# A change to a kernel

A Trainium2 kernel in raw Bass. Each change is traced through the code before it is run; then its result is given, and at the end why.

## The inputs

From the reference program:

~~~python
D_MODEL = 1024
BATCH = 1
SEQ = 512
DEPTH = 1
CHUNK = 64
Q_BLOCK = 128
HEAD_DIM = 64
N_HEADS_SB = 8
N_HEADS_FOX = 8
D_SB = N_HEADS_SB * HEAD_DIM
D_FOX = N_HEADS_FOX * HEAD_DIM
N_BRANCH = 2
IN_SIZES = (D_SB, D_SB, D_SB, D_SB,
            D_FOX, D_FOX, D_FOX, D_FOX,
            N_HEADS_FOX,
            N_BRANCH * D_MODEL)
D_IN = sum(IN_SIZES)
EPS = 1e-6
NEG_BIG = -1e30
N_MEM = 256
MIX_WIDTH = D_MODEL
DA_WIDTH = MIX_WIDTH // 2
CV_WIDTH = MIX_WIDTH - DA_WIDTH
DA_HEADS = 4
DA_VDIM = DA_WIDTH // DA_HEADS
DA_QKDIM = DA_VDIM // 2
ROT_DIM = DA_QKDIM // 4
ROPE_THETA = 500000.0
CV_KERNEL = 31
X_HEADS = 4
X_HEAD_DIM = D_MODEL // X_HEADS
D_FF = 2816
FFN_KERNEL = 3
Q_COLS = DA_HEADS * 2 * DA_QKDIM
K_COLS = DA_HEADS * 2 * DA_QKDIM
V_COLS = DA_HEADS * DA_VDIM
CV_COLS = 2 * CV_WIDTH
IN_COLS = Q_COLS + K_COLS + V_COLS + CV_COLS
_drawn_inputs = setup_inputs
def setup_inputs(seed=0):
    out = dict(first_inputs(seed))
    for name, value in second_inputs(seed + 1).items():
        if name != "x":
            out[name + "_2"] = value
    return out
def setup_inputs(seed=0):
    import zlib
    import numpy as np
    out = dict(_drawn_inputs(seed))
    spreads = {}
    factors = {'norm_g': 5.564,
     'b_gate': 8.0,
     'norm_mix_g_2': 3.1,
     'lam_q1_2': 8.0,
     'lam_k1_2': 2.839,
     'subln_g_2': 5.929,
     'cv_dw_b_2': 3.525,
     'cv_ln_g_2': 6.006,
     'cv_ln_b_2': 6.723,
     'norm_cross_g_2': 8.0,
     'norm_mem_g_2': 8.0,
     'norm_ffn_g_2': 3.988,
     'norm_final_g_2': 2.855}
    for name, (base, spread) in spreads.items():
        noise = np.random.default_rng([zlib.crc32(name.encode()), seed]).standard_normal(out[name].shape)
        drawn = base * np.exp(spread * noise) if base else spread * noise
        out[name] = __import__('jax').numpy.asarray(drawn.astype(out[name].dtype))
    for name, factor in factors.items():
        out[name] = (out[name] * factor).astype(out[name].dtype)
    return out
~~~

## The kernel

This version passes the check below. Parts that the changes do not touch are left out, as marked.

~~~python
from contextlib import ExitStack
import numpy as np
import concourse.bass as bass
from concourse import mybir
F32 = mybir.dt.float32
F32R = mybir.dt.float32r
BF16 = mybir.dt.bfloat16
I32 = mybir.dt.int32
ALU = mybir.AluOpType
ACT = mybir.ActivationFunctionType
AX_X = mybir.AxisListType.X
P = 128
T = 512
D = 1024
KC = 8
M = 256
# ... lines 17 to 19 left out
U = 1024
# ... lines 21 to 78 left out
    def __init__(self, name, step=1):
        self.name, self.step, self.sem, self.n, self.value, self.counting = name, step, None, 0, {}, True
    def up(self, *key):
        self.n += self.step
        if self.counting:
            assert key not in self.value, (self.name, key)
            self.value[key] = self.n
        else:
            assert self.value[key] == self.n, (self.name, key)
        return self.sem, self.step
    def at(self, key):
        return self.value[key]
class Nothing:
    def then_inc(self, sem, n):
        return self
class Engine:
    def __init__(self, e=None):
        self.e, self.passed, self.none = e, {}, Nothing()
    def wait_ge(self, signal, *key):
        if self.e is None:
            return
        n = signal.at(key)
        if self.passed.get(signal.name, 0) < n:
            self.passed[signal.name] = n
            self.e.wait_ge(signal.sem, n)
    def mm(self, out, lhs, rhs, start, stop, skip=False):
        return self.none if self.e is None else self.e.matmul(out, lhs, rhs, start=start, stop=stop,
                                                              skip_group_check=skip)
    def turn(self, out, in_, ident):
        return self.none if self.e is None else self.e.transpose(out, in_, ident)
    def fn(self, out, in_, func, **kw):
        return self.none if self.e is None else self.e.activation(out, in_, func, **kw)
    def tt(self, out, a, b, op):
        return self.none if self.e is None else self.e.tensor_tensor(out, a, b, op)
    def stt(self, out, a, s, b, op0, op1):
        return self.none if self.e is None else self.e.scalar_tensor_tensor(out, a, s, b, op0, op1)
    def ts(self, out, a, s1, op0, s2=None, op1=None):
        if self.e is None:
            return self.none
        return self.e.tensor_scalar(out, a, s1, s2, op0) if op1 is None else self.e.tensor_scalar(out, a, s1, s2, op0, op1)
    def cp(self, out, in_):
        return self.none if self.e is None else self.e.tensor_copy(out, in_)
# ... lines 121 to 124 left out
    def zero(self, out):
        return self.none if self.e is None else self.e.memset(out, 0.0)
    def dma(self, out, in_):
        return self.none if self.e is None else self.e.dma_start(out, in_)
# ... lines 129 to 136 stand in the diff
    return [(br + "q", c), gate_unit(2 * m), (br + "k", c), (br + "z", c), gate_unit(2 * m + 1)]
def unit_order():
# ... lines 139 to 147 left out
    for i in range(4):
        u += [("oa", i), ("ob", i)]
# ... lines 150 to 160 stand in the diff
    u += [("wo2", f) for f in range(8)]
    u += [("cq", 0), ("cq", 1)]
    for h in range(4):
        u += [("ck", 2 * h), ("ck", 2 * h + 1), ("cv", h, 0), ("cv", h, 1)]
        u += [("cq", 2 * h), ("cq", 2 * h + 1)] if h else []
# ... lines 166 to 170 left out
UNITS = unit_order()
PLACE = {u: j for j, u in enumerate(UNITS)}
N_ADA = 16
RING = 4
OFF = [0, 512, 896, 1152]
# ... lines 176 to 181 left out
def build(nc, args):
    units, gate_w, par, con, msk, xin, memin, posin, lamin, out = args
    kept = nc.dram_tensor("kept", (16, P, T), F32, kind="Internal").ap()
    off = [16512]
    def at(name, shape, dt, offset=None):
        nb = int(np.prod(shape[1:])) * (2 if dt == BF16 else 4)
        if offset is None:
            offset = off[0]
            off[0] += (nb + 31) // 32 * 32
        assert offset + nb <= 229344, (name, offset + nb)
        return nc.alloc_sbuf_tensor_at(name, list(shape), dt, offset=offset)
    RAW = [at(f"raw{i}", [P, U], F32) for i in range(RING)]
    WH = [at(f"wh{i}", [P, U], F32R) for i in range(RING)]
    WL = [at(f"wl{i}", [P, U], F32R) for i in range(RING)]
    HH = at("hh", [P, KC, T], F32R)
    HL = at("hl", [P, KC, T], F32R)
    TM = [at(f"tm{i}", [P, T], F32) for i in range(7)]
# ... lines 199 to 207 left out
    SQh = [at(f"sqh{i}", [P, T], F32R) for i in range(2)]
    SQl = [at(f"sql{i}", [P, T], F32R) for i in range(2)]
    GE = [at(f"ge{i}", [P, T], F32, sq0 + o) for i, o in enumerate((0, 4096, 6144))]
    base = off[0]
    X = at("x", [P, KC, T], F32)
    a1 = off[0]
    off[0] = base
# ... lines 215 to 239 left out
    off[0] = a1
    RB = at("rb", [P, T], F32)
    b2 = off[0]
# ... lines 243 to 252 stand in the diff
    V2l = at("v2l", [P, 4, T], F32R)
    dq0 = off[0]
# ... lines 255 to 259 left out
    YF = at("yf", [P, 4, T], F32)
    ATh = at("ath", [P, 4, 256], F32R)
    ATl = at("atl", [P, 4, 256], F32R)
    RT = [at(f"rt{i}", [P, T], F32) for i in range(2)]
    RTh = at("rth", [P, T], F32R)
# ... lines 265 to 272 stand in the diff
    Ol = at("ol", [P, KC, T], F32R, dq0)
    MTh = at("mth", [P, KC, M], F32R, v20)
    MTl = at("mtl", [P, KC, M], F32R, v20 + 8192)
    off[0] = yf0
# ... lines 277 to 283 left out
    off[0] = b2
# ... lines 285 to 288 left out
    PS = [nc.alloc_psum_tensor(f"ps{i}", [P, T], F32) for i in range(8)]
    signals = []
    def sig(name, step=1):
        signals.append(Signal(name, step))
        return signals[-1]
    l_raw = [sig(f"l_raw{i}", 16) for i in range(RING)]
    l_par, l_x, l_xb, l_cont, l_con, l_msk, l_x2, l_mem, l_pos, l_lam, l_out = (
        sig(n, 16) for n in ("l_par", "l_x", "l_xb", "l_cont", "l_con", "l_msk", "l_x2", "l_mem", "l_pos", "l_lam", "l_out"))
# ... lines 297 to 299 left out
    s_wh, s_wl, s_unit = sig("s_wh"), sig("s_wl"), sig("s_unit")
    s_sq, s_sqha, s_sqhd, s_sqlp, s_sqld, s_sum = (
        sig(n) for n in ("s_sq", "s_sqha", "s_sqhd", "s_sqlp", "s_sqld", "s_sum"))
    s_root, s_sqrt, s_spread = sig("s_root"), sig("s_sqrt"), sig("s_spread")
    s_conr, s_mk, s_mod, s_modp, s_modc, s_gain = (
        sig(n) for n in ("s_conr", "s_mk", "s_mod", "s_modp", "s_modc", "s_gain"))
    s_ht, s_hh, s_hl = sig("s_ht"), sig("s_hh"), sig("s_hl")
    s_vh, s_vl, s_qh, s_ql, s_kh, s_kl, s_sz = (
        sig(n) for n in ("s_vh", "s_vl", "s_qh", "s_ql", "s_kh", "s_kl", "s_sz"))
    s_z, s_relu, s_abs, s_exp, s_ln, s_sp, s_sph, s_spl = (
        sig(n) for n in ("s_z", "s_relu", "s_abs", "s_exp", "s_ln", "s_sp", "s_sph", "s_spl"))
    s_cum, s_ew, s_ewh, s_ewl, s_pv, s_gy, s_yh, s_yl = (
        sig(n) for n in ("s_cum", "s_ew", "s_ewh", "s_ewl", "s_pv", "s_gy", "s_yh", "s_yl"))
    s_fz, s_fd, s_fa, s_fp = sig("s_fz"), sig("s_fd"), sig("s_fa"), sig("s_fp")
    s_max, s_bias, s_pe, s_rc, s_pn, s_dn = (
        sig(n) for n in ("s_max", "s_bias", "s_pe", "s_rc", "s_pn", "s_dn"))
    s_turn, s_pth, s_ptl = sig("s_turn"), sig("s_pth"), sig("s_ptl")
# ... lines 317 to 324 stand in the diff
        sig(n) for n in ("s_lnp", "s_lnd", "s_lny", "s_lna", "s_ych", "s_ycl", "s_sub", "s_ydh", "s_ydl"))
    s_mt, s_mth, s_mtl, s_mx, s_mxh, s_mxl = (
        sig(n) for n in ("s_mt", "s_mth", "s_mtl", "s_mx", "s_mxh", "s_mxl"))
    s_ckh, s_ckl, s_cvh, s_cvl, s_cqx, s_cqh, s_cql, s_cn, s_cv, s_oh, s_ol = (
        sig(n) for n in ("s_ckh", "s_ckl", "s_cvh", "s_cvl", "s_cqx", "s_cqh", "s_cql", "s_cn", "s_cv", "s_oh", "s_ol"))
    s_cbz, s_cb, s_c0, s_c1, s_c2, s_silu, s_zz, s_zh, s_zl, s_xf = (
        sig(n) for n in ("s_cbz", "s_cb", "s_c0", "s_c1", "s_c2", "s_silu", "s_zz", "s_zh", "s_zl", "s_xf"))
# ... lines 332 to 337 left out
    def pcol(name, j=0, rows=P):
        return par_sb[0:rows, POFF[name] + j:POFF[name] + j + 1]
# ... lines 340 to 346 left out
    def mg(tiles, k):
        return tiles[0][:, k, :] if k < 4 else tiles[1][:, k - 4, :]
    def tensor_program(pe):
        bank = [None] * 8
        def take(b):
            if bank[b]:
                pe.wait_ge(bank[b][0], *bank[b][1])
            bank[b] = None
        def chunks(name, b, ks, first, last, xh, xl, hs, ls, n=T):
# ... lines 356 to 359 left out
            for k in ks:
# ... lines 361 to 366 left out
                end = pe.mm(PS[b][:, 0:n], WL[s][:, w], xh(k), False, last and k == ks[-1])
            if last:
                end.then_inc(*s_unit.up(name))
        def half(name, part, b, xh, xl, hs, ls, n=T, nk=8):
            ks = range(nk // 2) if part == 0 else range(nk // 2, nk)
            chunks(name, b, ks, part == 0, part == 1, xh, xl, hs, ls, n)
        def hhalf(gen, name, part, b):
            half(name, part, b, lambda k: HH[:, k, :], lambda k: HL[:, k, :],
                 lambda k: (s_hh, gen, k), lambda k: (s_hl, gen, k))
        def hproj(gen, name, b):
            hhalf(gen, name, 0, b)
            hhalf(gen, name, 1, b)
        def sums(key, b, ones, p, hs, ls, first, last, n=T):
            pe.wait_ge(hs, *key)
            pe.mm(PS[b][:, 0:n], con_r(ones), SQh[p][:, 0:n], first, False)
            pe.wait_ge(ls, *key)
            pe.mm(PS[b][:, 0:n], con_r(ones), SQl[p][:, 0:n], False, last).then_inc(*s_sum.up(*key))
# ... lines 384 to 402 left out
        bank[7] = (s_root, ("x", "mult"))
        spread("x", 7, TM[2])
        bank[7] = (s_root, ("x", "out"))
# ... lines 406 to 553 left out
        def pv_b(h):
# ... lines 555 to 558 left out
            for j in range(4):
# ... lines 560 to 563 left out
                last = pe.mm(PS[b][:, 128 * j:T], vl, PTh[:, j, 128 * j:T], False, j == 3)
# ... lines 565 to 581 left out
        def oproj(name, br, b0, yh, yl):
            s = PLACE[name] % RING
            for g in range(2):
                take(b0 + g)
                pe.wait_ge(s_wh, name)
                for k in range(4):
# ... lines 588 to 593 left out
                    last = pe.mm(PS[b0 + g][:, :], WL[s][:, w], yh[:, k, :], False, k == 3)
            last.then_inc(*s_unit.up(name))
        for u in range(4):
# ... lines 597 to 600 left out
            oproj(("ob", u), "b", b0 + 2, VAh, VAl)
# ... lines 602 to 608 stand in the diff
                    sums((gen + "2", f), 6, "o1024", 1, s_sqhd, s_sqld, f == 0, f == 7)
            for f in range(KC):
                b = banks[f % len(banks)]
                if f < lead:
                    chunks((nm, f), b, end, False, True, xh, xl, hs, ls)
                else:
                    half((nm, f), 0, b, xh, xl, hs, ls)
                    half((nm, f), 1, b, xh, xl, hs, ls)
                bank[b] = (s_x, (gen, f))
                if f == 1:
                    take(7)
                    if both:
                        take(6)
                if f:
# ... lines 623 to 634 stand in the diff
        spread("m2", 6, TM[3])
        bank[6] = (s_root, ("m2", "out"))
# ... lines 637 to 645 left out
        def dproj(h, step):
            b, nm = 0, ("dq", "dk")[step // 3]
            if step % 3 < 2:
                hhalf("m", (nm, h), step % 3, b)
                return
            pe.wait_ge(s_rl, nm, h)
            pe.wait_ge(s_rx, nm, h, 1)
            pe.mm(PS[b][:, :], con_r("rot"), RTh[:, :], True, False)
            pe.mm(PS[b][:, :], con_r("rot"), RTl[:, :], False, True).then_inc(*s_rot.up(nm, h))
            bank[b] = (s_rx, (nm, h, 2))
        def cw(j, q, part):
            s = PLACE["cw", j, q] % RING
# ... lines 658 to 672 stand in the diff
                    bank[1] = (s_ac, (j,))
        def qk_d(n):
            h, i = n // 4, n % 4
            p, m = h % 2, 128 * (i + 1)
            pe.wait_ge(s_dl, "dq", h)
            pe.wait_ge(s_dl, "dk", h)
# ... lines 679 to 691 left out
        def pv_d(s):
            h, q, js = s // 2, s % 2, 2 * (s % 2) + 2
            take(7)
            pe.wait_ge(s_ptl, "d", 2 * s)
            pe.wait_ge(s_ptl, "d", 2 * s + 1)
            for j in range(js):
                o = max(0, 128 * j - 256 * q)
                vh, vl = (x[:, j, h * 128:(h + 1) * 128] for x in (V2h, V2l))
                pe.wait_ge(s_vl, "d", j)
                pe.mm(PS[7][:, o:256], vh, ATh[:, j, o:256], j == 0, False)
                pe.mm(PS[7][:, o:256], vh, ATl[:, j, o:256], False, False)
                last = pe.mm(PS[7][:, o:256], vl, ATh[:, j, o:256], False, j == js - 1)
            last.then_inc(*s_pv.up("d", s))
            bank[7] = (s_yf, (s,))
# ... lines 706 to 731 stand in the diff
        conv(1)
        dproj(0, 2)
# ... lines 734 to 746 stand in the diff
            h, step = d_step(n)
            if step is not None:
                dproj(h, step)
            if n < 14:
# ... lines 751 to 784 stand in the diff
                take(6)
                for k in range(KC):
# ... lines 787 to 789 left out
                    last = pe.mm(PS[6][:, 0:M], con_r("o1024"), MTl[:, k, :], False, k == 7)
                last.then_inc(*s_sum.up("mem"))
            if f == 4:
# ... lines 793 to 800 stand in the diff
        bank[0], bank[1] = (s_cqx, (0,)), (s_cqx, (1,))
        mt = (lambda k: MTh[:, k, :], lambda k: MTl[:, k, :], lambda k: (s_mxh, k), lambda k: (s_mxl, k))
        def cstep(h, step):
# ... lines 804 to 808 left out
            elif step == 4:
                for u in range(2):
                    s = PLACE["cv", h, u] % RING
                    for m in range(2):
                        if u == 0:
                            take(m)
                        for kk in range(4):
# ... lines 816 to 820 left out
                            last = pe.mm(PS[m][:, 0:256], MTl[:, k, m * 128:(m + 1) * 128], WH[s][:, w], False, k == 7)
# ... lines 822 to 831 left out
        def qk_c(h):
            p = h % 2
            for i in range(4):
                b = 2 + i
                take(b)
                for g in range(2):
# ... lines 838 to 843 left out
                    last = pe.mm(PS[b][:, 0:M], ol, CKh[p][:, g, :], False, g == 1)
# ... lines 845 to 850 left out
        def pv_c(h):
            p = h % 2
            for g in range(2):
                b = 6 + g
                take(b)
                for m in range(2):
# ... lines 857 to 862 left out
                    last = pe.mm(PS[b][:, :], vl, CPh[:, m, :], False, m == 1)
                last.then_inc(*s_pv.up("c", h, g))
                bank[b] = (s_ol, (2 * h + g,))
        for step in range(5):
            cstep(0, step)
        qk_c(0)
        for h in range(4):
# ... lines 870 to 873 left out
            if h < 3:
                for step in range(3, 9):
                    cstep(h + 1, step)
# ... lines 877 to 883 stand in the diff
        def down(g, gen=None):
            nk = min(8, 22 - 8 * g)
            zz = [(8 * g + k) % NZ for k in range(nk)]
            for f in range(KC):
# ... lines 888 to 891 left out
                bank[b] = (s_x, ("o" if gen else g, f))
                if gen and f == 1:
                    take(7)
                if gen and f:
# ... lines 896 to 902 stand in the diff
        for g, (n0, n1) in enumerate(((0, 9), (9, 17), (17, 22))):
# ... lines 904 to 907 left out
        bank[7] = (s_root, ("o", "mult"))
# ... lines 909 to 911 left out
    def ncol(norm, m=4):
        return nrm[:, N_COL[norm]:N_COL[norm] + m]
# ... lines 914 to 928 left out
        return (br, c) if c < 4 else ("b", 0)
# ... lines 930 to 936 stand in the diff
        return ("b", 2 * c - 3, 0) if c >= 2 else ("a", 2 * c + 5, 0)
# ... lines 938 to 941 left out
    def scalar_program(act):
        def hi(name):
            j = PLACE[name]
            if j >= N_ADA + RING:
                act.wait_ge(s_unit, UNITS[j - RING])
            act.wait_ge(l_raw[j % RING], j)
            act.fn(WH[j % RING][:, :], RAW[j % RING][:, :], ACT.Copy).then_inc(*s_wh.up(name))
        def refill(name):
            if PLACE[name] + RING < len(UNITS):
                hi(UNITS[PLACE[name] + RING])
        def root(norm, cols):
            act.wait_ge(s_root, norm, "prod" if norm == "m2" else "col")
            act.fn(cols, cols, ACT.Sqrt, bias=eps).then_inc(*s_sqrt.up(norm))
        def square(t, key, src, **kw):
            act.fn(t, src, ACT.Square, **kw).then_inc(*s_sq.up(*key))
# ... lines 957 to 973 left out
        def vproj(br, nm, dh):
            for u in range(4):
                if u == 3:
                    for t in range(4):
# ... lines 978 to 981 left out
                        if br == "d":
                            act.wait_ge(s_root, "m2", "cols")
                            act.fn(dh[:, t, :], PS[2 + t][:, :], ACT.Copy,
                                   scale=sm[:, 64 + t:65 + t]).then_inc(*s_vh.up(br, t))
# ... lines 986 to 1130 left out
        for j in range(4):
            if j:
                refill(("u", j))
                refill(("u", 4 + j))
            act.wait_ge(s_ux, j, 1)
# ... lines 1136 to 1148 stand in the diff
            if step % 3 != 1:
                return
            refill((nm, h))
            act.wait_ge(s_unit, (nm, h))
            n = d_order.index((nm, h))
            if n:
                act.wait_ge(s_rot, *d_order[n - 1])
            act.fn(RTh[:, :], PS[b][:, :], ACT.Copy).then_inc(*s_rh.up(nm, h))
        def qk_d(n):
            m = 128 * (n % 4 + 1)
            for c in range(2):
                t = TM[n % 3] if c else TM[3 + n % 2]
                act.wait_ge(s_cp, 3)
# ... lines 1162 to 1168 left out
        def join_d(n):
            m, t1 = 128 * (n % 4 + 1), TM[3 + n % 2]
            act.wait_ge(s_rc, "d", n, 0)
            act.fn(t1[:, 0:m], t1[:, 0:m], ACT.Copy, scale=scol(2 * n, 3)).then_inc(*s_pn.up("d", n))
# ... lines 1173 to 1179 left out
        def pv_d(s):
            h, q = s // 2, s % 2
            act.wait_ge(s_xn, 7)
# ... lines 1183 to 1204 stand in the diff
            h, step = d_step(n)
            if step is not None:
                dproj(h, step)
            if n < 14:
# ... lines 1209 to 1238 stand in the diff
            refill(("wo2", f))
            if f >= 2:
                act.wait_ge(s_sqld, "c", f - 2)
# ... lines 1242 to 1325 left out
        def conv(f, n, t):
            act.wait_ge(s_cb, f)
            if n >= 3:
                act.wait_ge(s_zl, n - 3)
            else:
                act.wait_ge(s_sqld, "f", 7)
                act.wait_ge(s_spread, "f")
            act.fn(t[:, :], CB[(2 * n + (f >= 22)) % 4][:, 2:2 + T], ACT.Copy,
                   scale=pcol("ffn_dw_w_2", 88 + f)).then_inc(*s_c0.up(f))
# ... lines 1335 to 1356 left out
    def vector_program(dve):
        def split_low(l, src, h, key, s_l):
            dve.tt(l, src, f32(h), ALU.subtract).then_inc(*s_l.up(*key))
        def root_cols(norm, b, t, key, m=4):
# ... lines 1361 to 1375 left out
        def square_parts(key, t, p):
            dve.wait_ge(s_sq, *key)
            dve.cp(SQh[p][:, :], t).then_inc(*s_sqhd.up(*key))
            dve.wait_ge(s_sqhd, *key)
            dve.tt(SQl[p][:, :], t, f32(SQh[p][:, :]), ALU.subtract).then_inc(*s_sqld.up(*key))
# ... lines 1381 to 1618 left out
        for f in range(KC):
# ... lines 1620 to 1627 left out
            if f:
                dve.wait_ge(s_sum, "m2", f - 1)
# ... lines 1630 to 1636 left out
        dve.wait_ge(s_root, "m", "cols")
        dve.tt(rc2, ncol("m"), ncol("m"), ALU.mult).then_inc(*s_root.up("m2", "sq"))
        dve.wait_ge(s_root, "m2", "sq")
        dve.tt(rc2, rc2, ncol("m2"), ALU.mult).then_inc(*s_root.up("m2", "prod"))
        dve.wait_ge(s_sqrt, "m2")
        dve.recip(rc2, rc2).then_inc(*s_root.up("m2", "inv"))
        dve.wait_ge(s_root, "m2", "inv")
        dve.tt(rc2, rc2, ncol("m"), ALU.mult).then_inc(*s_root.up("m2", "cols"))
        diag("m", TM[4], rc2, "m2")
# ... lines 1646 to 1658 stand in the diff
            dve.wait_ge(s_unit, ("u", j))
            dve.tt(t1, PS[b0][:, :], RB[:, :], ALU.mult).then_inc(*s_ux.up(j, 0))
            dve.wait_ge(s_unit, ("u", 4 + j))
# ... lines 1662 to 1672 stand in the diff
            dh, dl = ((DQh, DQl), (DKh, DKl))[step // 3]
            p = h % 2
            if step % 3 == 1:
                dve.wait_ge(s_rh, nm, h)
                split_low(RTl[:, :], PS[b][:, :], RTh[:, :], (nm, h), s_rl)
                dve.wait_ge(s_tab, "st")
                dve.tt(TM[5][:, :], PS[b][:, :], CT[:, :], ALU.mult).then_inc(*s_rx.up(nm, h, 1))
            if step % 3 == 2:
                dve.wait_ge(s_rot, nm, h)
                dve.tt(TM[6][:, :], PS[b][:, :], STb[:, :], ALU.mult).then_inc(*s_rx.up(nm, h, 2))
                dve.wait_ge(s_rx, nm, h, 2)
                dve.tt(TM[6][:, :], TM[6][:, :], TM[5][:, :], ALU.add).then_inc(*s_rx.up(nm, h, 3))
                dve.wait_ge(s_rx, nm, h, 3)
                if h >= 2:
                    dve.wait_ge(s_z, "d", 4 * h - 5, 1)
                dve.cp(dh[p][:, :], TM[6][:, :]).then_inc(*s_dh.up(nm, h))
                dve.wait_ge(s_dh, nm, h)
# ... lines 1690 to 1693 left out
        def join_d(n):
            m, t1, t2 = 128 * (n % 4 + 1), TM[3 + n % 2], TM[n % 3]
# ... lines 1696 to 1698 left out
            dve.ts(scol(2 * n + 1, 3), scol(2 * n + 1, 3), sm[:, 24:25], ALU.mult).then_inc(*s_rc.up("d", n, 2))
            dve.wait_ge(s_pn, "d", n)
            dve.wait_ge(s_rc, "d", n, 2)
            dve.stt(t2[:, 0:m], t2[:, 0:m], scol(2 * n + 1, 3), t1[:, 0:m], ALU.mult, ALU.add).then_inc(*s_dn.up(n))
        def turn_d(n):
            i, o = n % 4, 128 * (n % 2)
# ... lines 1705 to 1720 stand in the diff
        def sub_high(h):
            dve.wait_ge(s_sub, h)
# ... lines 1723 to 1744 stand in the diff
        for n in range(16):
            h, step = d_step(n)
            if step is not None:
                dproj(h, step)
# ... lines 1749 to 1751 left out
            if step in (1, 4):
# ... lines 1753 to 1791 stand in the diff
            dve.tt(X[:, f, :], PS[b][:, :], X[:, f, :], ALU.add).then_inc(*s_x.up(gen, f))
        def memory(f):
# ... lines 1794 to 1798 left out
            if f in (5, 6):
                for k in range(4 * f - 20, 4 * f - 16):
# ... lines 1801 to 1805 left out
                    dve.wait_ge(s_root, "mem", "out")
# ... lines 1807 to 1825 left out
        def cq(f):
# ... lines 1827 to 1888 left out
        def conv(f, n, t):
            q = fed.index(f)
            b, cb = 2 * (n % 2) + (f >= 22), CB[q % 4]
            dve.wait_ge(s_unit, ("up", f))
            dve.wait_ge(s_root, "f", "out")
            if q >= 4:
                dve.wait_ge(s_c0, fed[q - 4])
            dve.tt(cb[:, 2:2 + T], PS[b][:, :], RB[:, :], ALU.mult).then_inc(*s_cb.up(f))
            dve.wait_ge(s_cb, f)
            dve.wait_ge(s_cbz, q % 4)
            dve.wait_ge(s_c0, f)
            dve.stt(t, cb[:, 1:1 + T], pcol("ffn_dw_w_2", 44 + f), t, ALU.mult, ALU.add).then_inc(*s_c1.up(f))
            dve.wait_ge(s_c1, f)
            dve.stt(t, cb[:, 0:T], pcol("ffn_dw_w_2", f), t, ALU.mult, ALU.add).then_inc(*s_c2.up(f))
# ... lines 1903 to 1930 left out
    def pool_program(pool):
        def low(name):
# ... lines 1933 to 1937 left out
            for o in range(0, U, 256):
                w = slice(o, o + 256)
                last = pool.tt(WL[j % RING][:, w], RAW[j % RING][:, w], f32(WH[j % RING][:, w]), ALU.subtract)
            last.then_inc(*s_wl.up(name))
        def refill(name):
            if PLACE[name] + RING < len(UNITS):
                low(UNITS[PLACE[name] + RING])
        def parts(l, src, h, key, s_l):
            pool.tt(l, src, f32(h), ALU.subtract).then_inc(*s_l.up(*key))
        for k in range(KC):
            pool.wait_ge(s_sqha, "x", k)
            if k >= 2:
                pool.wait_ge(s_sum, "x", k - 2)
# ... lines 1951 to 1955 left out
        pool.zero(f32(FT[:, :])).then_inc(*s_fz.up(0))
        for name in UNITS[PLACE["ak", 0] + 1:PLACE["oa", 0]]:
            refill(name)
        for u in range(4):
            refill(("oa", u))
            refill(("ob", u))
            for f in (2 * u, 2 * u + 1):
                pool.wait_ge(s_mh, f)
                pool.wait_ge(s_pv, "b", 7)
                parts(mg((VBl, MG2l), f), TM[2 * (f % 3)][:, :], mg((VBh, MG2h), f), (f,), s_ml)
        for f in range(KC):
            refill(("wo", f))
# ... lines 1968 to 1988 stand in the diff
            if f in (1, 2):
# ... lines 1990 to 1993 left out
            if f in (5, 6):
                pool.wait_ge(s_sum, "mem")
# ... lines 1996 to 2002 left out
        pool.wait_ge(s_sum, "f", 7)
        for i in range(4):
            pool.zero(CB[i][:, 0:2]).then_inc(*s_cbz.up(i))
# ... lines 2006 to 2110 left out
        elif k in ("aq", "ak", "az", "bq", "bk", "bz"):
            o = {"aq": 0, "ak": 512, "az": 1536, "bq": 2048, "bk": 2560, "bz": 3584}[k]
            b = cols(win, o + 128 * u[1])
        elif k in ("av", "bv"):
# ... lines 2115 to 2119 left out
        elif k in ("oa", "ob"):
# ... lines 2121 to 2165 left out
def kernel(**inputs):
# ... lines 2167 to 2182 left out
    args = [nc.dram_tensor(n, a.shape, mybir.dt.from_np(a.dtype), kind="ExternalInput").ap()
            for n, a in arrays.items()]
    args.append(nc.dram_tensor("out", (D, T), F32, kind="ExternalOutput").ap())
# ... lines 2186 to 2188 left out
~~~

## The check

Each version is built for the chip and then run in the instruction-level simulator with its race detector on. The run must end, and the outputs must be finite and agree with the reference within bounds. A version can fail by a data race, a semaphore race, a deadlock, NaN or inf, wrong values, a read of memory that it has not written, or a refusal by the build. The simulator fills memory that was never written with NaN and refuses most reads of bytes that still belong to an earlier tile.

## Change 1, to the kernel above

~~~diff
--- before.py
+++ after.py
@@ -129,8 +129,10 @@
 def f32(ap):
     return ap.bitcast(F32)
 D_STEP = {0: (1, 3), 1: (1, 4), 2: (2, 0), 3: (2, 1), 4: (2, 3), 5: (2, 4), 6: (3, 0), 7: (3, 1), 8: (3, 3), 9: (3, 4)}
-CW_HALVES = (2, 2, 1, 2, 1, 2, 1, 2, 1, 2, 3, 3, 2, 2, 0, 0)
-assert sum(CW_HALVES) == 26
+CW_HALVES = (2, 1, 1, 1, 1, 1, 1, 1, 1, 1, 1, 0, 0, 0, 0, 0)
+CW_BEFORE = 4
+TAP_STEPS = (3, 3, 3, 3, 3, 3, 2, 2, 0, 0, 0, 0, 0, 0, 0, 0)
+assert CW_BEFORE + sum(CW_HALVES) == 16
 def gate_unit(n):
     return "g", 8 * (n % 2) + n // 2
 def beside(br, c, m):
@@ -150,11 +152,11 @@
     u += [("wo", f) for f in range(8)]
     u += [("u", 4 * x + j) for j in range(4) for x in range(2)]
     u += [("dv", i) for i in range(4)]
-    u += [("dq", 0), ("cw", 0, 0), ("dk", 0), ("cw", 0, 1), ("dq", 1), ("cw", 0, 2)]
-    done = 6
+    u += [("dq", 0), ("cw", 2, 0), ("dk", 0), ("dq", 1), ("cw", 2, 1)]
+    done = CW_BEFORE
     for n in range(16):
         step = D_STEP.get(n, (0, 0))
-        more = [("cw", x // 8, x // 2 % 4) for x in range(done, done + CW_HALVES[n]) if x % 2]
+        more = [("cw", 2 + x // 8, x // 2 % 4) for x in range(done, done + CW_HALVES[n]) if x % 2]
         done += CW_HALVES[n]
         u += [(("dq", "dk")[step[1] // 3], step[0])] if step[1] in (1, 4) else []
         u += more
@@ -243,10 +245,15 @@
     CT = at("ct", [P, T], F32)
     STb = at("stb", [P, T], F32)
     cp0 = off[0]
-    CPAh = at("cpah", [P, 4, T + 30], F32R)
+    CPF = at("cpf", [P, 2, T + 30], F32)
+    ac0 = off[0]
+    off[0] += 4096
     cp1 = off[0]
-    CPAl = at("cpal", [P, 4, T + 30], F32R)
-    AC = at("ac", [P, 4, T], F32, cp0)
+    CPAh = at("cpah", [P, 2, T + 30], F32R)
+    cp2 = off[0]
+    CPAl = at("cpal", [P, 2, T + 30], F32R)
+    o_ac, o_yc = (ac0, ac0 + 2048, cp1, cp1 + 2176), (cp0, cp0 + 2176, cp2, cp2 + 2176)
+    AC = [at(f"ac{j}", [P, T], F32, o_ac[j]) for j in range(4)]
     LM = at("lm", [P, 384], F32, cp0 + 6912)
     v20 = off[0]
     V2h = at("v2h", [P, 4, T], F32R)
@@ -265,8 +272,8 @@
     RTl = at("rtl", [P, T], F32R)
     YDh = at("ydh", [P, 4, T], F32R, dq0)
     YDl = at("ydl", [P, 4, T], F32R, yf0)
-    YCh = at("ych", [P, 4, T], F32R, cp1)
-    YCl = at("ycl", [P, 4, T], F32R, cp0)
+    YCh = [at(f"ych{j}", [P, T], F32R, o_yc[j]) for j in range(4)]
+    YCl = [at(f"ycl{j}", [P, T], F32R, o_ac[j]) for j in range(4)]
     off[0] = b2
     Oh = at("oh", [P, KC, T], F32R)
     CPh = at("cph", [P, 2, T], F32R)
@@ -317,8 +324,8 @@
     s_gl, s_sg, s_gp, s_gs, s_mh, s_ml, s_x = (
         sig(n) for n in ("s_gl", "s_sg", "s_gp", "s_gs", "s_mh", "s_ml", "s_x"))
     s_fm, s_tab, s_taba, s_taa, s_xn = sig("s_fm"), sig("s_tab"), sig("s_taba"), sig("s_taa"), sig("s_xn")
-    s_ux, s_us, s_cp, s_cph, s_cpl, s_pad, s_ac = (
-        sig(n) for n in ("s_ux", "s_us", "s_cp", "s_cph", "s_cpl", "s_pad", "s_ac"))
+    s_ux, s_us, s_cp, s_cph, s_cpl, s_pad, s_tap, s_ac = (
+        sig(n) for n in ("s_ux", "s_us", "s_cp", "s_cph", "s_cpl", "s_pad", "s_tap", "s_ac"))
     s_rh, s_rl, s_rx, s_rot, s_dh, s_dl, s_yf = (
         sig(n) for n in ("s_rh", "s_rl", "s_rx", "s_rot", "s_dh", "s_dl", "s_yf"))
     s_lnp, s_lnd, s_lny, s_lna, s_ych, s_ycl, s_sub, s_ydh, s_ydl = (
@@ -602,7 +609,7 @@
             for g in range(2):
                 for x in range(2):
                     bank[b0 + 2 * x + g] = (s_gp, (2 * u + g, x))
-        def out_proj(nm, gen, banks, xh, xl, hs, ls, lead=0, end=None, both=False, hook=None):
+        def out_proj(nm, gen, banks, xh, xl, hs, ls, following, lead=0, end=None, both=False, hook=None):
             def add(f):
                 sums((gen, f), 7, "o1024", 0 if both else f % 2, s_sqhd, s_sqld, f == 0, f == 7)
                 if both:
@@ -623,12 +630,13 @@
                     add(f - 1)
                     if hook:
                         hook(f)
+            following()
             add(7)
             bank[7] = (s_root, (gen, "mult"))
         out_proj("wo", "m", (0, 1, 2), lambda k: mg((VBh, MG2h), k), lambda k: mg((VBl, MG2l), k),
-                 lambda k: (s_mh, k), lambda k: (s_ml, k), both=True)
+                 lambda k: (s_mh, k), lambda k: (s_ml, k), lambda: hhalf("m", ("u", 0), 0, 0), both=True)
         bank[6] = (s_root, ("m2", "mult"))
-        hproj("m", ("u", 0), 0)
+        hhalf("m", ("u", 0), 1, 0)
         hproj("m", ("u", 4), 1)
         spread("m", 7, TM[4])
         bank[7] = (s_root, ("m", "out"))
@@ -658,15 +666,15 @@
             if part == 0:
                 if q == 0:
                     take(1)
-                    pe.wait_ge(s_pad, 1)
+                    pe.wait_ge(s_pad, 2)
                     pe.wait_ge(s_cpl, j)
                 pe.wait_ge(s_wh, ("cw", j, q))
             for x in TAPS[q][4 * part:4 * part + 4]:
                 w = slice(128 * (x % 8), 128 * (x % 8) + 128)
-                pe.mm(PS[1][:, :], WH[s][:, w], CPAh[:, j, x:x + T], x == 0, False)
-                pe.mm(PS[1][:, :], WH[s][:, w], CPAl[:, j, x:x + T], False, False)
+                pe.mm(PS[1][:, :], WH[s][:, w], CPAh[:, j - 2, x:x + T], x == 0, False)
+                pe.mm(PS[1][:, :], WH[s][:, w], CPAl[:, j - 2, x:x + T], False, False)
                 pe.wait_ge(s_wl, ("cw", j, q))
-                last = pe.mm(PS[1][:, :], WL[s][:, w], CPAh[:, j, x:x + T], False, x == 30)
+                last = pe.mm(PS[1][:, :], WL[s][:, w], CPAh[:, j - 2, x:x + T], False, x == 30)
             if part == 1:
                 last.then_inc(*s_unit.up(("cw", j, q)))
                 if q == 3:
@@ -706,26 +714,26 @@
         def ln_mean(j):
             if j == 0:
                 take(0)
-            sums(("ln", j), 0, "o512", j % 2, s_sqhd, s_sqld, j == 0, j == 3)
+            sums(("ln", j), 0, "o512", sq_place("ln", j), s_sqhd, s_sqld, j == 0, j == 3)
             bank[0] = (s_lnd, (3,))
-        def ln_square():
-            take(1)
-            for j in range(4):
-                sums(("lv", j), 1, "o512", j % 2, s_sqhd, s_sqld, j == 0, j == 3)
+        def ln_square(j):
+            if j == 0:
+                take(1)
+            sums(("lv", j), 1, "o512", sq_place("lv", j), s_sqhd, s_sqld, j == 0, j == 3)
             bank[1] = (s_root, ("lv", "mult"))
         def sub_sum(h):
             take(7)
-            sums(("sub", h), 7, "o128", h % 2, s_sqhd, s_sqld, True, True)
+            sums(("sub", h), 7, "o128", sq_place("sub", h), s_sqhd, s_sqld, True, True)
             bank[7] = (s_root, (("sub", h), "mult"))
         def sub_out(h):
             spread(("sub", h), 7, RT[0])
             bank[7] = (s_sub, (h,))
         def wo2(f, ks, first):
             chunks(("wo2", f), 2 + f, ks, first, False, *yd)
-        yd = (lambda k: mg((YDh, YCh), k), lambda k: mg((YDl, YCl), k),
+        yd = (lambda k: YDh[:, k, :] if k < 4 else YCh[k - 4][:, :], lambda k: YDl[:, k, :] if k < 4 else YCl[k - 4][:, :],
               lambda k: (s_ydh, k) if k < 4 else (s_ych, k - 4), lambda k: (s_ydl, k) if k < 4 else (s_ycl, k - 4))
         def conv(x):
-            cw(x // 8, x // 2 % 4, x % 2)
+            cw(2 + x // 8, x // 2 % 4, x % 2)
         dproj(0, 0)
         dproj(0, 1)
         conv(0)
@@ -734,13 +742,11 @@
         dproj(0, 3)
         dproj(0, 4)
         conv(2)
-        conv(3)
         dproj(0, 5)
         dproj(1, 0)
         dproj(1, 1)
         qk_d(0)
-        conv(4)
-        conv(5)
+        conv(3)
         dproj(1, 2)
         qk_d(1)
         for n in range(16):
@@ -751,34 +757,32 @@
                 qk_d(n + 2)
             if n and n % 2 == 0:
                 pv_d(n // 2 - 1)
-            x0, x1 = cw_done(n), cw_done(n + 1)
-            for x in range(x0, min(x0 + 2, x1)):
+            for x in range(cw_done(n), cw_done(n + 1)):
                 conv(x)
             turn_d(n)
-            for x in range(x0 + 2, x1):
-                conv(x)
             if step in (1, 4):
                 dproj(h, step + 1)
             if n in (5, 9, 13):
-                sub_sum(n // 4 - 1 if n != 5 else 0)
-                sub_out(n // 4 - 1 if n != 5 else 0)
-            if n == 10:
-                ln_mean(0)
-                ln_mean(1)
-            if n == 11:
-                ln_mean(2)
-            if n == 14:
-                ln_mean(3)
-                for f in range(3):
-                    wo2(f, (0, 1, 2), True)
-                ln_square()
+                sub_sum(n // 4 - 1)
+            if n in (7, 11, 15):
+                sub_out(n // 4 - 1)
+            if n in (10, 11, 12):
+                for j in {10: (0, 1), 11: (2,), 12: (3,)}[n]:
+                    ln_mean(j)
+            if n in (14, 15):
+                ln_square(2 * n - 28)
+                ln_square(2 * n - 27)
         pv_d(7)
+        for f in range(3):
+            wo2(f, (0, 1), True)
         spread("lv", 0, RT[1])
         bank[0] = (s_lny, (3,))
+        for f in range(3):
+            wo2(f, (2,), False)
         sub_sum(3)
         for f in range(3):
             wo2(f, (4, 5, 6, 7), False)
-            if f == 0:
+            if f == 1:
                 sub_out(3)
         def mem_sums(f):
             if f == 3:
@@ -793,8 +797,8 @@
                 bank[6] = (s_root, ("mem", "mult"))
                 spread("mem", 6, TM[6], n=M)
                 bank[6] = (s_root, ("mem", "out"))
-        out_proj("wo2", "c", (2, 3, 4, 5), *yd, lead=3, end=(3,), hook=mem_sums)
-        hproj("c", ("cq", 0), 0)
+        out_proj("wo2", "c", (2, 3, 4, 5), *yd, lambda: hhalf("c", ("cq", 0), 0, 0), lead=3, end=(3,), hook=mem_sums)
+        hhalf("c", ("cq", 0), 1, 0)
         hproj("c", ("cq", 1), 1)
         spread("c", 7, TM[5])
         bank[7] = (s_root, ("c", "out"))
@@ -877,7 +881,7 @@
                 qk_c(h + 1)
             pv_c(h)
         out_proj("co", "f", (0, 1, 2), lambda k: Oh[:, k, :], lambda k: Ol[:, k, :],
-                 lambda k: (s_oh, k), lambda k: (s_ol, k))
+                 lambda k: (s_oh, k), lambda k: (s_ol, k), lambda: hhalf("f", ("up", 0), 0, 0))
         def up(f, b):
             hproj("f", ("up", f), b)
             bank[b] = (s_cb, (f,))
@@ -896,7 +900,9 @@
                     sums(("o", f - 1), 7, "o1024", (f - 1) % 2, s_sqhd, s_sqld, f == 1, False)
             if gen:
                 sums(("o", 7), 7, "o1024", 1, s_sqhd, s_sqld, False, True)
-        for f, b in ((0, 0), (22, 1), (1, 2), (23, 3)):
+        hhalf("f", ("up", 0), 1, 0)
+        bank[0] = (s_cb, (0,))
+        for f, b in ((22, 1), (1, 2), (23, 3)):
             up(f, b)
         spread("f", 7, TM[5])
         bank[7] = (s_root, ("f", "out"))
@@ -930,7 +936,11 @@
     def d_step(n):
         return D_STEP.get(n, (0, None))
     def cw_done(n):
-        return 6 + sum(CW_HALVES[:n])
+        return CW_BEFORE + sum(CW_HALVES[:n])
+    sq_order = ([("sub", 0), ("sub", 1)] + [("ln", j) for j in range(4)] + [("sub", 2)] + [("lv", j) for j in range(4)] +
+                [("sub", 3)])
+    def sq_place(*key):
+        return sq_order.index(key) % 2
     def before_q(br, c):
         if br == "a":
             return ("a", 2 * c - 3, 0) if c >= 2 else None
@@ -1136,13 +1146,13 @@
             act.fn(u_tile(j, 1)[:, :], u_tile(j, 1)[:, :], ACT.Sigmoid).then_inc(*s_us.up(j))
         vproj("d", "dv", V2h)
         def conv(x):
-            j, q = x // 8, x // 2 % 4
+            j, q = 2 + x // 8, x // 2 % 4
             if x % 2 == 0:
                 return
             refill(("cw", j, q))
             if q == 3:
                 act.wait_ge(s_unit, ("cw", j, 3))
-                act.fn(AC[:, j, :], PS[1][:, :], ACT.Identity, bias=pcol("cv_dw_b_2", j)).then_inc(*s_ac.up(j))
+                act.fn(AC[j][:, :], PS[1][:, :], ACT.Identity, bias=pcol("cv_dw_b_2", j)).then_inc(*s_ac.up(j))
         d_order = [(nm, h) for h in range(4) for nm in ("dq", "dk")]
         def dproj(h, step):
             b, nm = 0, ("dq", "dk")[step // 3]
@@ -1183,22 +1193,19 @@
             act.wait_ge(s_pv, "d", s)
             act.fn(YF[:, h, 256 * q:256 * q + 256], PS[7][:, 0:256], ACT.Copy).then_inc(*s_yf.up(s))
         def sub_sum(h):
-            if h == 3:
-                act.wait_ge(s_sqld, "lv", 3)
-            elif h:
+            if h:
                 act.wait_ge(s_spread, ("sub", h - 1))
             act.wait_ge(s_yf, 2 * h)
             act.wait_ge(s_yf, 2 * h + 1)
             square(RT[0][:, :], ("sub", h), YF[:, h, :])
-            if h < 3:
-                root(("sub", h), ncol(("sub", h)))
+        def sub_root(h):
+            root(("sub", h), ncol(("sub", h)))
         dproj(0, 1)
         conv(1)
         dproj(0, 4)
-        conv(3)
         dproj(1, 1)
         qk_d(0)
-        conv(5)
+        conv(3)
         qk_d(1)
         join_d(0)
         for n in range(16):
@@ -1209,30 +1216,27 @@
                 qk_d(n + 2)
             if n and n % 2 == 0:
                 pv_d(n // 2 - 1)
-            x0, x1 = cw_done(n), cw_done(n + 1)
-            for x in range(x0, min(x0 + 2, x1)):
+            for x in range(cw_done(n), cw_done(n + 1)):
                 conv(x)
             turn_d(n)
-            for x in range(x0 + 2, x1):
-                conv(x)
             if n < 15:
                 join_d(n + 1)
+            if n in (4, 8, 12):
+                sub_sum(n // 4 - 1)
             if n in (5, 9, 13):
-                sub_sum(n // 4 - 1 if n != 5 else 0)
-            if n == 14:
-                for j in range(4):
+                sub_root(n // 4 - 1)
+            if n in (13, 14):
+                for j in (2 * n - 26, 2 * n - 25):
                     act.wait_ge(s_lnd, j)
-                    if j == 0:
-                        act.wait_ge(s_spread, ("sub", 2))
                     if j >= 2:
                         act.wait_ge(s_sqld, "lv", j - 2)
-                    square(RT[j % 2][:, :], ("lv", j), AC[:, j, :])
+                    square(TM[5 + j % 2][:, :], ("lv", j), AC[j][:, :])
+        pv_d(7)
         root("lv", ncol("lv"))
-        pv_d(7)
         sub_sum(3)
         for j in range(4):
             act.wait_ge(s_lny, j)
-            act.fn(AC[:, j, :], AC[:, j, :], ACT.Silu, scale=pcol("cv_ln_g_2", j),
+            act.fn(AC[j][:, :], AC[j][:, :], ACT.Silu, scale=pcol("cv_ln_g_2", j),
                    bias=pcol("cv_ln_b_2", j)).then_inc(*s_lna.up(j))
         root(("sub", 3), ncol(("sub", 3)))
         for f in range(KC):
@@ -1646,13 +1650,28 @@
         spread_out("m", 7, RB[:, :])
         diag("m2", TM[3], ncol("m"), "m")
         spread_out("m2", 6, YF[:, 0, :])
-        dve.wait_ge(s_root, "m2", "out")
-        for f in range(KC):
-            dve.stt(X[:, f, :], X[:, f, :], pcol("final_g", f), YF[:, 0, :], ALU.mult, ALU.mult).then_inc(*s_xn.up(f))
         dve.wait_ge(s_root, "m", "out")
         dve.wait_ge(s_taba, "c")
         dve.tt(CT[:, :], CT[:, :], RB[:, :], ALU.mult).then_inc(*s_tab.up("ct"))
         dve.tt(STb[:, :], STb[:, :], RB[:, :], ALU.mult).then_inc(*s_tab.up("st"))
+        def scale_x(fs):
+            for f in fs:
+                dve.wait_ge(s_root, "m2", "out")
+                dve.stt(X[:, f, :], X[:, f, :], pcol("final_g", f), YF[:, 0, :], ALU.mult, ALU.mult).then_inc(*s_xn.up(f))
+        taken = []
+        def taps(m):
+            for n in range(len(taken), min(len(taken) + m, 62)):
+                j, x = n // 31, n % 31
+                taken.append(n)
+                i, w = CPF[:, j, x:x + T], pcol("cv_dw_w_2", 4 * x + j)
+                dve.wait_ge(s_pad, 0)
+                dve.wait_ge(s_cp, j)
+                if x == 0:
+                    dve.ts(AC[j][:, :], i, w, ALU.mult, pcol("cv_dw_b_2", j), ALU.add).then_inc(*s_tap.up(j, x))
+                    continue
+                dve.wait_ge(s_tap, j, x - 1)
+                s = s_tap.up(j, x) if x < 30 else s_ac.up(j)
+                dve.stt(AC[j][:, :], i, w, AC[j][:, :], ALU.mult, ALU.add).then_inc(*s)
         for j in range(4):
             b0, b1 = ((0, 1), (2, 3), (4, 5), (0, 1))[j]
             t1, t2 = u_tile(j, 0)[:, :], u_tile(j, 1)[:, :]
@@ -1662,11 +1681,17 @@
             dve.tt(t2, PS[b1][:, :], RB[:, :], ALU.mult).then_inc(*s_ux.up(j, 1))
             dve.wait_ge(s_us, j)
             dve.wait_ge(s_tab, "l")
-            dve.tt(t1, t1, t2, ALU.mult).then_inc(*s_cp.up(j))
-            dve.wait_ge(s_cp, j)
-            dve.cp(CPAh[:, j, 30:30 + T], t1).then_inc(*s_cph.up(j))
-            dve.wait_ge(s_cph, j)
-            split_low(CPAl[:, j, 30:30 + T], t1, CPAh[:, j, 30:30 + T], (j,), s_cpl)
+            if j < 2:
+                dve.tt(CPF[:, j, 30:30 + T], t1, t2, ALU.mult).then_inc(*s_cp.up(j))
+            else:
+                dve.tt(t1, t1, t2, ALU.mult).then_inc(*s_cp.up(j))
+                dve.wait_ge(s_cp, j)
+                dve.cp(CPAh[:, j - 2, 30:30 + T], t1).then_inc(*s_cph.up(j))
+                dve.wait_ge(s_cph, j)
+                split_low(CPAl[:, j - 2, 30:30 + T], t1, CPAh[:, j - 2, 30:30 + T], (j,), s_cpl)
+            if j == 0:
+                scale_x(range(KC))
+            taps((0, 6, 6, 14)[j])
         v_low("d", V2h, V2l)
         def dproj(h, step):
             b, nm = 0, ("dq", "dk")[step // 3]
@@ -1705,16 +1730,19 @@
             dve.wait_ge(s_pth, "d", n)
             split_low(ATl[:, 0:i + 1, o:o + 128], PS[6][:, 0:128 * (i + 1)].rearrange("p (j t) -> p j t", j=i + 1),
                       ATh[:, 0:i + 1, o:o + 128], ("d", n), s_ptl)
-        def sub_sum(h):
-            if h == 3:
-                dve.wait_ge(s_sum, "lv", 3)
-            elif h:
-                dve.wait_ge(s_sum, "ln", 2) if h == 2 else dve.wait_ge(s_sum, "sub", 0)
-            square_parts(("sub", h), RT[0][:, :], h % 2)
+        def parts_free(*key):
+            n = sq_order.index(key)
+            if n >= 2:
+                dve.wait_ge(s_sum, *sq_order[n - 2])
+        def sub_parts(h):
+            parts_free("sub", h)
+            square_parts(("sub", h), RT[0][:, :], sq_place("sub", h))
+        def sub_cols(h):
             root_cols(("sub", h), 7, RT[1], ("sub", h))
-        def sub_out(h):
+        def sub_inverse(h):
             root_inverse(("sub", h))
             diag(("sub", h), RT[0], ncol(("sub", h)), ("sub", h))
+        def sub_out(h):
             dve.wait_ge(s_spread, ("sub", h))
             dve.wait_ge(s_tab, "sg")
             dve.stt(YF[:, h, :], YF[:, h, :], sm[:, 25:26], PS[7][:, :], ALU.mult, ALU.mult).then_inc(*s_sub.up(h))
@@ -1723,22 +1751,26 @@
             dve.wait_ge(s_z, "d", 11, 1)
             dve.cp(YDh[:, h, :], YF[:, h, :]).then_inc(*s_ydh.up(h))
         def ln_parts(j):
-            if j == 0:
-                dve.wait_ge(s_sum, "sub", 0)
-            if j == 1:
-                dve.wait_ge(s_sum, "sub", 1)
-            if j == 2:
-                dve.wait_ge(s_sum, "ln", 0)
-            if j == 3:
-                dve.wait_ge(s_sum, "ln", 1)
+            p = sq_place("ln", j)
+            parts_free("ln", j)
             dve.wait_ge(s_ac, j)
-            dve.cp(SQh[j % 2][:, :], AC[:, j, :]).then_inc(*s_sqhd.up("ln", j))
+            dve.cp(SQh[p][:, :], AC[j][:, :]).then_inc(*s_sqhd.up("ln", j))
             dve.wait_ge(s_sqhd, "ln", j)
-            dve.tt(SQl[j % 2][:, :], AC[:, j, :], f32(SQh[j % 2][:, :]), ALU.subtract).then_inc(*s_sqld.up("ln", j))
-        for step in (1, 2, 4, 5):
-            dproj(0, step)
+            dve.tt(SQl[p][:, :], AC[j][:, :], f32(SQh[p][:, :]), ALU.subtract).then_inc(*s_sqld.up("ln", j))
+        def lv_parts(j):
+            parts_free("lv", j)
+            square_parts(("lv", j), TM[5 + j % 2][:, :], sq_place("lv", j))
+        dproj(0, 1)
+        taps(3)
+        dproj(0, 2)
+        taps(3)
+        dproj(0, 4)
+        taps(3)
+        dproj(0, 5)
+        taps(3)
         dproj(1, 1)
         qk_d(0)
+        taps(2)
         dproj(1, 2)
         qk_d(1)
         join_d(0)
@@ -1753,39 +1785,42 @@
                 dproj(h, step + 1)
             if n < 15:
                 join_d(n + 1)
+            if n in (4, 8, 12):
+                sub_parts(n // 4 - 1)
             if n in (5, 9, 13):
-                sub_sum(n // 4 - 1 if n != 5 else 0)
-                sub_out(n // 4 - 1 if n != 5 else 0)
-            if n == 10:
-                ln_parts(0)
-                ln_parts(1)
-            if n == 11:
-                ln_parts(2)
+                sub_cols(n // 4 - 1)
+            if n in (6, 10, 14):
+                sub_inverse(n // 4 - 1)
+            if n in (7, 11, 15):
+                sub_out(n // 4 - 1)
+            if n in (11, 15):
+                for h in ((0, 1) if n == 11 else (2,)):
+                    sub_high(h)
+            taps(TAP_STEPS[n])
+            if n in (9, 10, 11):
+                for j in {9: (0, 1), 10: (2,), 11: (3,)}[n]:
+                    ln_parts(j)
             if n == 12:
-                sub_high(0)
-                sub_high(1)
-            if n == 13:
-                sub_high(2)
-            if n == 14:
-                ln_parts(3)
                 dve.wait_ge(s_sum, "ln", 3)
                 for j in range(4):
-                    dve.tt(AC[:, j, :], PS[0][:, :], AC[:, j, :], ALU.subtract).then_inc(*s_lnd.up(j))
-                for j in range(4):
-                    if j >= 2:
-                        dve.wait_ge(s_sum, "lv", j - 2)
-                    square_parts(("lv", j), RT[j % 2][:, :], j % 2)
+                    dve.tt(AC[j][:, :], PS[0][:, :], AC[j][:, :], ALU.subtract).then_inc(*s_lnd.up(j))
+            if n in (13, 14):
+                lv_parts(2 * n - 26)
+                lv_parts(2 * n - 25)
+        assert len(taken) == 62
         root_cols("lv", 1, RT[0], ("lv", 3))
         root_inverse("lv")
         diag("lv", RT[1], ncol("lv"), "lv")
         dve.wait_ge(s_spread, "lv")
         for j in range(4):
             dve.wait_ge(s_lnd, j)
-            dve.stt(AC[:, j, :], AC[:, j, :], -1.0, PS[0][:, :], ALU.mult, ALU.mult).then_inc(*s_lny.up(j))
-        sub_sum(3)
+            dve.stt(AC[j][:, :], AC[j][:, :], -1.0, PS[0][:, :], ALU.mult, ALU.mult).then_inc(*s_lny.up(j))
+        sub_parts(3)
+        sub_cols(3)
         for j in range(4):
             dve.wait_ge(s_lna, j)
-            dve.cp(YCh[:, j, :], AC[:, j, :]).then_inc(*s_ych.up(j))
+            dve.cp(YCh[j][:, :], AC[j][:, :]).then_inc(*s_ych.up(j))
+        sub_inverse(3)
         sub_out(3)
         sub_high(3)
         def add_out(gen, f, b):
@@ -1968,21 +2003,20 @@
         refill(("u", 0))
         refill(("u", 4))
         pool.wait_ge(s_unit, ("wo", 7))
-        pool.zero(f32(CPAh[:, :, 0:30])).then_inc(*s_pad.up(0))
-        pool.zero(f32(CPAl[:, :, 0:30])).then_inc(*s_pad.up(1))
+        pool.zero(CPF[:, :, 0:30]).then_inc(*s_pad.up(0))
+        pool.zero(f32(CPAh[:, :, 0:30])).then_inc(*s_pad.up(1))
+        pool.zero(f32(CPAl[:, :, 0:30])).then_inc(*s_pad.up(2))
         def rows(h):
             pool.wait_ge(s_ydh, h)
             parts(YDl[:, h, :], YF[:, h, :], YDh[:, h, :], (h,), s_ydl)
-        for name in UNITS[PLACE["u", 1]:PLACE["cw", 3, 2]]:
+        for name in UNITS[PLACE["u", 1]:PLACE["wo2", 0]]:
             refill(name)
         rows(0)
         rows(1)
-        refill(("cw", 3, 2))
-        refill(("cw", 3, 3))
         rows(2)
         for j in range(4):
             pool.wait_ge(s_ych, j)
-            parts(YCl[:, j, :], AC[:, j, :], YCh[:, j, :], (j,), s_ycl)
+            parts(YCl[j][:, :], AC[j][:, :], YCh[j][:, :], (j,), s_ycl)
         rows(3)
         for f in range(KC):
             refill(("wo2", f))
~~~

### Trace

1. The hunks in order.
- Schedule tables: `CW_HALVES` sums to 12, plus `CW_BEFORE = 4` gives 16 halves. `TAP_STEPS` is new.
- `unit_order`: only `("cw", 2, q)` and `("cw", 3, q)` remain.
- SBUF: new `CPF`; `CPAh`/`CPAl` shrink to two rows; `AC`, `YCh`, `YCl` become lists.
- Signals: `s_tap` is added.
- `out_proj`: a `following` callback is issued before the last `add(7)`.
- `cw`: waits `s_pad 2`, uses index `j - 2`. Norm sums and the attention loop are rescheduled.
- Scalar: AC slices become tiles, lv squares move to TM[5]/TM[6], sub steps are split.
- Vector: `scale_x` moves, `taps` is new, sub/ln/lv steps are split.
- Pool: three pads; refills run to `("wo2", 0)`.

2. Space. `CPF` is 2·542·4 = 4336, rounded to 4352, so ac0 = cp0+4352. After 4096 more, cp1 = cp0+8448. `CPAh` takes 4352, so cp2 = cp0+12800, and the end is cp0+17152. The old end was 2·8672 = cp0+17344. The layout shrinks by 192 bytes, so space closes.

3. Aliases. AC[2] at cp1..+2048 lies in row 0 of `CPAh` (0..2168), and AC[3] at cp1+2176..+4224 lies in row 1 (2168..4336). Does AC[2] destroy the row that channel block 3 still needs? No: the rows are disjoint, and each write follows `act.wait_ge(s_unit, ("cw", j, 3))`. YCh[0] and YCh[1] lie in `CPF`, YCh[2] and YCh[3] in `CPAl`. YCl[j] is AC[j]'s own bytes, an in-place subtract after `s_ych`.

4. `LM` at cp0+6912..8448 now lies inside AC[1] (cp0+6400..8448). AC[1] is first written by `taps` after the `dve.wait_ge(s_tab, "l")` of the u loop. The readers of LM are left out; the gate that covered CPAh's old row 3 is still ahead of these writes. No pad reaches LM: they start at cp0+0, 2168, 8448, 10616, 12800 and 14968.

5. Taps. The u loop issues 0+6+6+14 = 26. The steps around dproj add 3·4+2, giving 40. `TAP_STEPS` adds 6·3+2·2 = 22, giving 62, which agrees with `assert len(taken) == 62`. Tap 30, the last of j=0, is issued in the second `taps(3)` after `dproj(0, 2)`. Tap 61, the last of j=1, is issued at n=7. Each tap after the first of its block waits on `s_tap` of the one before. Pad and product are awaited through `s_pad 0` and `s_cp j`. The operands are F32 in SBUF with [P,1] scalars. Whether `POFF` holds "cv_dw_w_2" is in left-out lines and is not judged.

6. Conv halves. Four precede the loop (x=0..3). n=0 runs x=4,5; n=1 runs 6; n=2 runs 7; n=3 runs 8; and so on to n=10, which runs 15. So j=2 ends at n=2 and j=3 at n=10. The weight units follow the same count.

7. Who increments `s_ac`? The scalar program still has `act.fn(AC[j][:, :], PS[1][:, :], ACT.Identity, ...).then_inc(*s_ac.up(j))`, now for j=2 and j=3. The vector program now has `s = s_tap.up(j, x) if x < 30 else s_ac.up(j)`, for j=0 and j=1. One semaphore is therefore raised by two engines. Does `Signal` cope with that? `up` does `self.n += self.step` and stores `self.value[key] = self.n`, one running count in the order the programs are traced; `wait_ge` waits for that count. A count identifies an event only if no increment traced later occurs before it.

8. What is the machine order? j=0 (DVE, around dproj(0,2)), j=2 (ACT, n=2), j=1 (DVE, n=7), j=3 (ACT, n=10). A whole program is traced before the next, so the counts are grouped by engine. The tracing order is left out, so both are tested.
- Scalar before vector (their order of definition): j=2→1, j=3→2, j=0→3, j=1→4.
- Vector before scalar: j=0→1, j=1→2, j=2→3, j=3→4.

9. Scalar first. The tensor program sets `bank[1] = (s_ac, (j,))` after j=2, and at x=8 in n=3 runs `take(1)`, a wait for s_ac ≥ 1. The DVE's j=0 increment, issued before the loop, also meets that wait. The wait is meant to say that ACT has emptied PS[1]; it can pass while ACT has not read the bank. Does another printed edge order them? ACT's Identity on PS[1] at n=2 precedes ACT's `turn_d(2)`. PE's own `turn_d(2)` feeds ACT rather than waiting for its copy; no printed line makes PE wait on an ACT result after that Identity before `conv(8)`. The Trainium skill's overview says engines are independent and synchronize only through semaphores. So different increments can meet one wait, and PS[1] may also be rewritten while ACT reads it.

10. Still scalar first: `ln_parts(1)` on DVE at n=9 waits for s_ac ≥ 4, which needs ACT's j=3 from x=15 at n=10. ACT reaches `conv(15)` only after its `qk_d(12)`; if that waits for DVE's maximum (those lines are left out), the run also stops there. It comes later than step 9.

11. Vector first: `take(1)` at n=3 waits for s_ac ≥ 3, which needs all of j=0, j=1 and j=2. DVE's j=1 comes at n=7, after DVE's `turn_d(3)`, which reads the PE transposes that PE issues after `conv(8)`. That is a cycle, hence a hang. Neither tracing order gives correct counts.

12. The remaining places. `sq_order` agrees with the PE sums: sub0 (n=5), sub1 (9), ln0,1 (10), ln2 (11), ln3 (12), sub2 (13), lv0,1 (14), lv2,3 (15), sub3. `parts_free` waits two places back: ln1 at n=9 needs sub1, issued by PE in n=9; lv1 at n=13 needs sub2, issued in n=13. These close.

13. `following` in `out_proj`: `hhalf("m", ("u", 0), 0, 0)` starts on bank 0 before `add(7)`, and its `take` waits on the bank's `s_x`. Bank 0 last held f=6 of the banks (0, 1, 2). With `("cq", 0)`, bank 0 was last spread "lv", awaited by `s_lny`. The second halves follow with no second start. This closes.

14. `s_pad` is raised by Pool alone: 0, 1, 2. The wait `s_pad 2` covers all three. `s_tap` is DVE alone. Only `s_ac` is shared.

15. Weighing: the fault that is met first is the shared `s_ac`. With scalar traced before vector, the bank-1 wait at n=3 can be met by the DVE's increment as well as ACT's, a semaphore race; the PS[1] overwrite and the hang at n=9 lie behind it. With the reverse order a hang comes first. The definition order favours the semaphore race.

Verdict before the run: it fails with a semaphore race (chance of passing: 4 in 100).

### Result

The version failed with a data race.

~~~text
PsumBankConflict: PSUM bank conflict (core 0): PE WRITE(ps1) and the earlier Activation READ(ps1) both use PSUM bank 1, partitions 0-31, and nothing orders them: the earlier instruction is Activation instruction #433 and engine PE is only synchronized with Activation instructions through #428.
Prior Instruction I-8702 : ACT Activation out=[dt.float32@ac2_123_set:[[512, 128], [1, 512]]] in=[dt.float32@ps1_set:[[512, 128], [1, 512]], dt.float32@par_sb_73_set+99:[[374, 128], [1, 1]], 1, 0] func=ActivationFunctionType.Identity  update:S[s_ac]++1
Current Instruction I-3846 :  PE Matmult wait:S[s_wh]>=87 out=[dt.float32@ps1_set:[[512, 128], [1, 512]]] in=[dt.float32r@cpah_119_set+542:[[1084, 128], [1, 512]], dt.float32r@wh2_55_set:[[1024, 128], [1, 128]]] start_tensor_calc=True stop_tensor_calc=False tile_size=(128, 128) tile_position=(0, 0) 
~~~

## Trying a fix

Step 9 found this: `s_ac` is raised by two engines. ACT #433 reads PS[1] into `ac2`; PE's conflicting write reads `cpah+542`, channel block 3's first tap, synchronized only through ACT #428. The repair must leave `s_ac` to ACT; `s_tap` already counts the DVE's taps.

~~~diff
--- before.py
+++ after.py
@@ -1671,5 +1671,5 @@
                     continue
                 dve.wait_ge(s_tap, j, x - 1)
-                s = s_tap.up(j, x) if x < 30 else s_ac.up(j)
+                s = s_tap.up(j, x)
                 dve.stt(AC[j][:, :], i, w, AC[j][:, :], ALU.mult, ALU.add).then_inc(*s)
         for j in range(4):
@@ -1754,5 +1754,8 @@
             p = sq_place("ln", j)
             parts_free("ln", j)
-            dve.wait_ge(s_ac, j)
+            if j < 2:
+                dve.wait_ge(s_tap, j, 30)
+            else:
+                dve.wait_ge(s_ac, j)
             dve.cp(SQh[p][:, :], AC[j][:, :]).then_inc(*s_sqhd.up("ln", j))
             dve.wait_ge(s_sqhd, "ln", j)
~~~

`s_ac` then counts only ACT's blocks 2 and 3, so `take(1)` at n=3 waits for ACT's read of PS[1]. `s_tap` counts 62 DVE taps in order; `ln_parts(0)` and `ln_parts(1)` at n=9 wait for taps issued by n=7, and `ln_parts(3)` at n=11 for ACT's n=10. No space or bank changes. The remaining risk is a fault in the later rescheduled norms, hidden so far; a pass is likely. Chance of passing: 82 in 100.

The patched version passed the check.

The passing run confirms that with `s_ac` left to ACT the bank conflict is gone and no second fault shows in the simulator; the patched version was not run on a chip. The patch cures the fault and gives up no part of the change: the 62 DVE taps stay. "The repair must leave `s_ac` to ACT" is too strong, since a separate signal for ACT's two reads, named in `bank[1]`, would also part the counts.

## Why change 1 failed

The rule comes from the code of `Signal.up` and `wait_ge`: a count names an event only if no increment traced later comes before it. The lines that call the programs are left out; the message fits the scalar program being traced first. PE's wait for j=2 is then a wait for at least 1, which DVE's last tap of j=0 has already met.

Before the change the printed lines raise `s_ac` in ACT's program alone, so `take(1)` did mean that the bank had been read. A chip would be exposed too: the Trainium skill's PSUM page says that two engines on one bank and quadrant at once raise an error and spoil data. That overlap was not run on a chip.

The trace in hindsight. Step 9 reached the cause and even the `PS[1]` overwrite, but step 15 put the semaphore race first, and the verdict named that instead of a data race. Both steps took it that either engine's increment might meet the wait.

The printed code orders them. Tap 30 is issued before DVE's `dproj(0, 4)`, whose `split_low` raises `s_rl` for dk, head 0. PE waits for that in `dproj(0, 5)` by `pe.wait_ge(s_rl, nm, h)`, well before `conv(8)`. ACT's `dproj(1, 1)` waits on the `s_rot` that PE raises after it, so ACT's increment for j=2 comes after the one that the wait counts. An uncounted increment ordered that way makes no semaphore race. What is left is an unordered bank access, the data race in the message.

Step 10's hang, `ln_parts(1)` needing a count of 4 at n=9, was not reached. The patched version does not have it, since that wait is now on `s_tap`. Step 11's tracing order does not fit the run, which reached the conflict.

To carry over. When a change lets a second engine raise a semaphore whose values are counted in traced order, compare traced order with run order and ask which increment actually meets each wait. If an earlier one always meets it, look at the access that the wait guarded.
